# A change to a kernel

A Trainium2 kernel in raw Bass. Each change is traced through the code before it is run; then its result is given, and at the end why.

## The inputs

From the reference program:

~~~python
D_MODEL = 1024
BATCH = 1
SEQ = 1024
DEPTH = 1
CHUNK = 64
Q_BLOCK = 128
HEAD_DIM = 64
N_HEADS_FOX = 8
N_HEADS_DSA = 8
IDX_HEADS = 8
IDX_DIM = 64
TOPK_MAX = 256
ROPE_THETA = 10000.0
N_GROUPS = 4
EXPERTS_PER_GROUP = 8
N_EXPERTS = N_GROUPS * EXPERTS_PER_GROUP
TOP_K_INNER = 2
D_EXPERT = 512
EPS = 1e-6
W_FOX = N_HEADS_FOX * HEAD_DIM
W_DSA = N_HEADS_DSA * HEAD_DIM
IN_SPLITS = (W_FOX, W_FOX, W_FOX, N_HEADS_FOX,
             W_DSA, HEAD_DIM, HEAD_DIM,
             IDX_HEADS * IDX_DIM, IDX_DIM, IDX_HEADS,
             D_MODEL, D_MODEL)
IN_COLS = 3 * W_FOX + N_HEADS_FOX + W_DSA + 2 * HEAD_DIM + IDX_HEADS * IDX_DIM + IDX_DIM + IDX_HEADS + 2 * D_MODEL
POOL_WINDOWS = (2, 4, 8, 16)
POOL_GROUPS = len(POOL_WINDOWS)
POOL_WIDTH = D_MODEL // 2
POOL_GROUP_DIM = POOL_WIDTH // POOL_GROUPS
RNN_WIDTH = D_MODEL
RNN_HEADS = 16
RNN_HEAD_DIM = RNN_WIDTH // RNN_HEADS
RNN_CONV = 4
LRU_C = 8.0
D_FF = 3 * D_MODEL
FFN_CONV = 3
PLE_DIM = 256
N_BRANCH = 2
def setup_inputs(seed=0):
    out = dict(first_inputs(seed))
    for name, value in second_inputs(seed + 1).items():
        if name != "x":
            out[name + "_2"] = value
    return out
def setup_inputs(seed=0):
    import zlib
    import numpy as np
    out = dict(_drawn_inputs(seed))
    spreads = {}
    factors = {'norm1_g': 4.293,
     'b_gate': 8.0,
     'qn_fox': 8.0,
     'kn_fox': 8.0,
     'qn_dsa': 8.0,
     'kn_dsa': 8.0,
     'router_b_grp': 33.189,
     'router_b_exp': 30.842,
     'b_rg_gates_2': 21.748,
     'ffn_conv_b_2': 5.176,
     'g_ple_gate_2': 8.0,
     'g_ple_post_2': 3.818,
     'norm2_g': 3.838,
     'g_mix_pre_2': 2.877,
     'g_mix_post_2': 3.319,
     'pool_scale_2': 3.786,
     'g_ffn_post_2': 3.512}
    for name, (base, spread) in spreads.items():
        noise = np.random.default_rng([zlib.crc32(name.encode()), seed]).standard_normal(out[name].shape)
        drawn = base * np.exp(spread * noise) if base else spread * noise
        out[name] = __import__('jax').numpy.asarray(drawn.astype(out[name].dtype))
    for name, factor in factors.items():
        out[name] = (out[name] * factor).astype(out[name].dtype)
    return out
~~~

## The kernel

This version passes the check below. Parts that the changes do not touch are left out, as marked.

~~~python
from contextlib import ExitStack
import numpy as np
import concourse.bass as bass
from concourse import mybir
F32 = mybir.dt.float32
F32R = mybir.dt.float32r
BF16 = mybir.dt.bfloat16
I32 = mybir.dt.int32
ACT = mybir.ActivationFunctionType
ALU = mybir.AluOpType
AX = mybir.AxisListType
ds = bass.ds
P = 128
D = 1024
T = 1024
KD = D // P
NB = T // P
HALF = 512
# ... lines 19 to 21 left out
EPS = 1e-6
# ... lines 23 to 74 left out
N0 = {}
_at = 0
for _name, _n in ITEMS:
    N0[_name] = _at
# ... lines 79 to 83 left out
def program(nc, A, out):
    alloc = nc.alloc_sbuf_tensor_at
    sems, suffix = {}, ""
    def S(name):
        if name not in sems:
            sems[name] = nc.alloc_semaphore(name=name + suffix)
        return sems[name]
# ... lines 91 to 102 left out
    wraw = alloc("wraw", [P, 2, KD, P], F32, offset=o_raw)
    whi = alloc("whi", [P, 2, KD, P], F32R, offset=o_whi)
    wlo = alloc("wlo", [P, 2, KD, P], F32R, offset=o_wlo)
    Ah = alloc("Ah", [P, KD, T], F32R, offset=o_ah)
    Al = alloc("Al", [P, KD, T], F32R, offset=o_al)
    Bh = alloc("Bh", [P, KD, T], F32R, offset=o_bh)
    Bl = alloc("Bl", [P, KD, T], F32R, offset=o_bl)
    C = alloc("C", [P, KD, T], F32, offset=o_c)
# ... lines 111 to 114 left out
    ident = small("ident", [P, P])
    identb = small("identb", [P, P], BF16)
    causb = small("causb", [P, P], BF16)
    meanD = small("meanD", [P, P])
# ... lines 119 to 122 left out
    MOD = small("MOD", [P, 48])
# ... lines 124 to 126 left out
    eps = small("eps", [P, 1])
# ... lines 128 to 195 left out
    WTOK = small("WTOK", [P, 2, NB])
# ... lines 197 to 216 left out
    G12 = alloc("G12", [P, 2, NB, D], F32, offset=o_bl)
    RG = alloc("RG", [P, KD, T], F32, offset=o_bh)
    UP = alloc("UP", [P, 4, T], F32, offset=o_bl)
    bdr = alloc("bdr", [P, 2, 8, P], F32, offset=o_bl + 16384)
# ... lines 221 to 232 left out
    acc = [nc.alloc_psum_tensor(f"acc{i}", [P, T], F32) for i in range(2)]
    XX = nc.alloc_psum_tensor("XX", [P, T], F32)
    X = [XX[:, i * HALF:(i + 1) * HALF] for i in range(2)]
    Y = nc.alloc_psum_tensor("Y", [P, T], F32)
# ... lines 237 to 247 left out
    w_land = [S("w_land0"), S("w_land1")]
    w_lo, w_used = S("w_lo"), S("w_used")
    acc_free = [S("acc_free0"), S("acc_free1")]
# ... lines 251 to 255 left out
    W2 = A["w_in_2"][0].rearrange("(k p) n -> p k n", p=P)
# ... lines 257 to 263 left out
    landed = {}
# ... lines 265 to 271 left out
    block = stage.enter_context(nc.Block())
    chains = {}
    def chain(e, name):
        if name not in chains:
            chains[name] = Chain(e, S(f"{name}_step"))
        chains[name].e = e
        return chains[name]
    taken = [0, 0]
    def take(r):
        taken[r] += 1
        return taken[r] - 1 or None
    def product_run(pe, n0, n, ih, il, k=KD, k0=0):
# ... lines 284 to 288 left out
    def load(sp, n, r, src, k=KD, m=P, first=False, part=0):
        if not first:
            sp.wait_ge(w_lo, n - 1)
        sp.dma_start(wraw[:, r, 0:k, part:part + m], src).then_inc(w_land[r], 16)
    def load_run(sp, n0, n, src_of, k=KD):
# ... lines 294 to 296 left out
    def split(pool, n, r, land, k=KD, m=P, first=False):
        ch = chain(pool, "pool")
        pool.wait_ge(w_land[r], land)
        if not first:
            pool.wait_ge(w_used, n - 1)
        ch(pool.tensor_tensor(whi[:, r, 0:k, 0:m], wraw[:, r, 0:k, 0:m], one[:, 0:1].unsqueeze(2).broadcast_to([P, k, m]),
                              ALU.mult))
        pool.tensor_tensor(wlo[:, r, 0:k, 0:m], wraw[:, r, 0:k, 0:m], whi[:, r, 0:k, 0:m].bitcast(F32),
                           ALU.subtract).then_inc(w_lo, 1)
    def split_run(pool, n0, n, k=KD):
        ch = chain(pool, "pool")
# ... lines 308 to 312 left out
    def product(pe, n, r, ih, il, k=KD, k0=0, m=P, free=None, ready=None, after=None, ahead=None):
        pe.wait_ge(w_lo, n + 1)
        if free is not None:
            pe.wait_ge(acc_free[r], free)
        for j in range(k):
            if ahead is not None:
                ahead(j)
            if ready is not None:
                pe.wait_ge(ready[0], ready[1] + j + 1)
# ... lines 322 to 329 left out
        last.then_inc(w_used, 1)
# ... lines 331 to 346 left out
    def _(pool):
        ch = chain(pool, "pool")
        for t, v in ((one, 1.0), (eps, EPS), (ident, 0.0), (identb, 0.0), (causb, 0.0), (strict, 1.0), (onesb, 1.0),
                     (meanD, 1.0 / D), (meanH, 0.0)):
            ch(pool.memset(t[:], v))
        ch(pool.memset(meanH[0:HD, 0:HD], 1.0 / HD))
        ch(pool.memset(meanH[HD:P, HD:P], 1.0 / HD))
        for t in (ident, identb):
            ch(pool.affine_select(out=t[:], in_=t[:], compare_op=ALU.not_equal, fill=1.0, base=0,
                                  pattern=[[-1, P]], channel_multiplier=1))
        ch(pool.affine_select(out=causb[:], in_=causb[:], compare_op=ALU.is_ge, fill=NEG, base=0,
                              pattern=[[-1, P]], channel_multiplier=1))
        ch(pool.affine_select(out=strict[:], in_=strict[:], compare_op=ALU.is_gt, fill=0.0, base=0,
                              pattern=[[1, P]], channel_multiplier=-1))
        pool.sem_inc(S("setup"), 1)
    @block.sync
    def _(sp):
# ... lines 364 to 384 left out
        sp.dma_start(tiles(x0T), C[:]).then_inc(S("x0T_st"), 16)
    @block.tensor
    def _(pe):
        pe.wait_ge(S("setup"), 1)
        pe.wait_ge(S("vec_in"), 16 * N_VEC)
        for t, n in enumerate(VROWS):
            last = pe.transpose(X[0][:, t * P:t * P + n], vrows[0:n, t, :], ident[0:n, 0:n])
        last.then_inc(S("setup"), 1)
        pe.wait_ge(S("x_in"), 16 * NB)
        for m in range(KD):
            free = take(m % 2)
            if free is not None:
                pe.wait_ge(acc_free[m % 2], free)
            for b in range(NB):
                last = pe.transpose(acc[m % 2][:, b * P:(b + 1) * P], xrows[:, b, m * P:(m + 1) * P], ident[:])
            last.then_inc(S("xT_ps"), 1)
    @block.scalar
    def _(act):
        ch = chain(act, "act")
        act.wait_ge(S("setup"), 3)
        ch(act.activation(cact[:, 0, :], vec("c", 0, 8), ACT.Sigmoid))
        act.sem_inc(S("setup"), 1)
        for m in range(KD):
            act.wait_ge(S("xT_ps"), m + 1)
            ch(act.activation(C[:, m, :], acc[m % 2][:], ACT.Copy))
            act.sem_inc(acc_free[m % 2], 1)
            act.sem_inc(S("xT_done"), 1)
    @block.vector
    def _(dve):
        ch = chain(dve, "dve")
# ... lines 415 to 429 left out
    def mean_square(tag, src, tmp, wait, summed=0, on_pe=False):
        @block.scalar
        def _(act):
            ch = chain(act, "act")
            act.preload_act_table_set(LN_EXP)
            for m in range(KD):
                wait(act, m)
                if m >= 2:
                    act.wait_ge(S(tag + "_sum"), m - 1)
                ch(act.activation(tmp[:, m % 2, :], src[:, m, :], ACT.Square))
                act.sem_inc(S(tag + "_sq"), 1)
            root(act, tag, tmp[:, 2, :], (tag + "_sum", KD) if on_pe else (tag + "_mean", 1))
        @block.tensor
        def _(pe):
            if not on_pe:
                pe.wait_ge(S(tag + "_sum"), KD)
            for m in range(KD if on_pe else 1):
                if on_pe:
                    pe.wait_ge(S(tag + "_sq"), m + 1)
                add_mean(pe, tmp[:, m % 2 if on_pe else 2, :], m == 0, m == KD - 1 or not on_pe,
                         tag + ("_sum" if on_pe else "_mean"))
        @block.vector
        def _(dve):
            ch = chain(dve, "dve")
            for m in range(KD if on_pe else summed, KD):
                dve.wait_ge(S(tag + "_sq"), m + 1)
                if m == 0:
                    ch(dve.tensor_copy(tmp[:, 2, :], tmp[:, 0, :]))
                else:
                    ch(dve.tensor_tensor(tmp[:, 2, :], tmp[:, 2, :], tmp[:, m % 2, :], ALU.add))
                dve.sem_inc(S(tag + "_sum"), 1)
            newton_step(dve, ch, tag, tmp[:, 2, :], tmp[:, 3, :])
    def add_mean(pe, squares, first, last, done):
        for h in range(2):
            ins = pe.matmul(Y[:, h * HALF:(h + 1) * HALF], meanD[:], squares[:, h * HALF:(h + 1) * HALF],
                            start=first, stop=last)
        ins.then_inc(S(done), 1)
    def root(act, tag, r, mean_done):
        ch = chain(act, "act")
        act.wait_ge(S(mean_done[0]), mean_done[1])
        ch(act.activation(r, Y[:], ACT.Ln, bias=eps[:]))
        ch(act.activation(r, r, ACT.Exp, scale=-0.5))
        act.sem_inc(S(tag + "_root"), 1)
    def newton_step(dve, ch, tag, r, t, to=None):
        dve.wait_ge(S(tag + "_root"), 1)
# ... lines 475 to 480 stand in the diff
        if dve is not None:
            dve.wait_ge(S(tag + "_hi"), m + 1)
            dve.scalar_tensor_tensor(Al[:, m, :], C[:, m, :], gain(m), Ah[:, m, :].bitcast(F32), ALU.mult, ALU.subtract)\
               .then_inc(S(tag + "_lo"), 1)
    def normed(tag, src, rstd, gain, shift, dh, dl, wait, keep=False):
        @block.vector
        def _(dve):
            ch = chain(dve, "dve")
            def scale(m):
                ch(dve.scalar_tensor_tensor(src[:, m, :], src[:, m, :], gain(m), rstd, ALU.mult, ALU.mult))
                dve.sem_inc(S(tag + "_scaled"), 1)
            def low(m):
                dve.wait_ge(S(tag + "_hi"), m + 1)
                if shift is None or keep:
                    low_part = dve.tensor_tensor(dl[:, m, :], src[:, m, :], dh[:, m, :].bitcast(F32), ALU.subtract)
                else:
                    low_part = dve.scalar_tensor_tensor(dl[:, m, :], src[:, m, :], shift(m), dh[:, m, :].bitcast(F32),
                                                        ALU.add, ALU.subtract)
                low_part.then_inc(S(tag + "_lo"), 1)
            wait(dve)
            scale(0)
            scale(1)
            for m in range(KD):
                if m + 2 < KD:
                    scale(m + 2)
                low(m)
        @block.scalar
        def _(act):
            for m in range(KD):
                act.wait_ge(S(tag + "_scaled"), m + 1)
                if keep:
                    chain(act, "act")(act.activation(src[:, m, :], src[:, m, :], ACT.Identity, bias=shift(m)))
                if shift is None or keep:
                    high_part = act.activation(dh[:, m, :], src[:, m, :], ACT.Copy)
                else:
                    high_part = act.activation(dh[:, m, :], src[:, m, :], ACT.Identity, bias=shift(m))
                high_part.then_inc(S(tag + "_hi"), 1)
    N1T = alloc("N1T", [P, 4, T], F32, offset=o_bh)
    mean_square("n1", C, N1T, lambda act, m: act.wait_ge(S("xT_done"), m + 1) if m else act.wait_ge(S("xT_ps"), 8),
                on_pe=True)
    @block.tensor
    def _(pe):
        for q in range(2):
            ada_columns(pe, TT[:, 2 + q, :], X[1][:, (1 - q) * 8:(1 - q) * 8 + 8], q + 1)
    def n1_wait(dve):
        dve.wait_ge(S("x0T_st"), 16)
    normed("n1", C, N1T[:, 2, :], lambda m: gm[:, 0, m:m + 1], lambda m: MOD[:, m:m + 1], Ah, Al, n1_wait)
# ... lines 528 to 531 left out
    def swap_halves(act, dst, src, done):
        for q in range(4):
            act.dma_start(dst[32 * q:32 * q + 32, :], src[32 * (q ^ 1):32 * (q ^ 1) + 32, :]).then_inc(done, 16)
# ... lines 535 to 550 left out
    DOTS_FROM = 4
    def dots_after(tile):
        first = max(0, 2 * (KD * tile - DOTS_FROM))
# ... lines 554 to 583 left out
    def _(pool):
        for n in range(Q0 + 12):
            split(pool, n, n % 2, landed[n], m=HD + 16 if n == 5 else P, first=n < 2)
    @block.tensor
    def _(pe):
# ... lines 589 to 592 left out
        def mean_of(src, bank, done):
# ... lines 594 to 596 left out
            last.then_inc(S(done), 1)
# ... lines 598 to 656 left out
    def _(act):
        ch = chain(act, "act")
        def out_of(n, *parts):
            act.wait_ge(w_used, n + 1)
            for dst, src, func, kw in parts:
                ch(act.activation(dst, src, func, **kw))
            act.sem_inc(acc_free[n % 2], 1)
# ... lines 664 to 713 left out
        def gate(j):
            act.wait_ge(w_used, G0 + j + 1)
# ... lines 716 to 718 left out
            act.sem_inc(acc_free[j % 2], 1)
            act.sem_inc(S("gate_done"), 1)
        def count_above(i):
            act.wait_ge(S("mid"), i + 1)
            for b in BY_ACT:
                ch(act.activation(junk_act[:, 0:SCW[b]], SCb[b], ACT.Sign, bias=bs[:, 2, b - 2:b - 1],
                                  scale=-1.0, accum_out=bs[:, 3, b - 2:b - 1]))
# ... lines 726 to 780 left out
    def _(dve):
        ch = chain(dve, "dve")
# ... lines 783 to 804 left out
        z, e, l, t, fz, before = (FZ[:, k, :, :] for k in (0, 1, 2, 3, 4, 5))
# ... lines 806 to 831 left out
        lo, goal, half_mid, above_hi = (X[1][:, 8 * k:8 * k + 6] for k in range(4))
        low, high, mid, cnt, need, hi, few, many = (bs[:, k, 0:6] for k in range(8))
# ... lines 834 to 906 left out
    def _(sp):
        sp.wait_ge(S("nF_st"), 16)
        sp.wait_ge(w_used, N0["qkd"] + 12)
# ... lines 910 to 924 left out
    def _(pe):
# ... lines 926 to 942 left out
        def turn(u):
            for s in (2 * u, 2 * u + 1):
                pe.wait_ge(S("p_ready"), s + 1)
                for i, (c, n) in enumerate(groups[s]):
                    g = g0[s] + i
                    if g >= 2:
                        pe.wait_ge(S("pt_ready"), g - 1)
                    for m in range(c, c + n):
                        last = pe.transpose(X[g % 2][:, (m - c) * P:(m - c + 1) * P], Pb[s % 6][:, m * P:(m + 1) * P],
                                            ident[:])
                    last.then_inc(S("p_turned"), 1)
# ... lines 954 to 983 left out
    def _(dve):
        ch = chain(dve, "dve")
        def biased(s):
# ... lines 987 to 993 left out
            bias = nFb[(2 * j + s % 2) % 4][:, 0:w] if kind == "fox" else SCb[b]
            ch(dve.tensor_tensor_reduce(Pb[s % 6][:, 0:w], acc[s % 2][:, 0:w], bias, -SCALE, 3e38, ALU.add, ALU.min,
                                        nmax(s)))
            dve.sem_inc(acc_free[s % 2], 1)
# ... lines 998 to 1028 left out
    def _(act):
        ch = chain(act, "act")
# ... lines 1031 to 1035 left out
        def turned(s):
            if s >= 4:
                act.wait_ge(S("pv"), s // 2 - 1)
            for i, (c, n) in enumerate(groups[s]):
                g = g0[s] + i
                act.wait_ge(S("p_turned"), g + 1)
                act.activation(PT[s % 4][:, c:c + n, :], X[g % 2][:, 0:n * P].rearrange("p (a b) -> p a b", b=P),
                               ACT.Copy).then_inc(S("pt_ready"), 1)
        def out_of_bank(u):
# ... lines 1045 to 1048 left out
            act.activation(dst[:, j, cols], Y[:, cols], ACT.Copy).then_inc(S("o_out"), 1)
# ... lines 1050 to 1062 left out
        for j in range(8):
            src = OF if j < 4 else OD
            act.activation(Ah[:, j, :], src[:, j % 4, :], ACT.Copy).then_inc(S("o_hi"), 1)
    @block.vector
    def _(dve):
        ch = chain(dve, "dve")
        for j in range(8):
            dve.wait_ge(S("o_hi"), 8 if j == 4 else j + 1)
            src = OF if j < 4 else OD
            ch(dve.tensor_tensor(Al[:, j, :], src[:, j % 4, :], Ah[:, j, :].bitcast(F32), ALU.subtract))
            dve.sem_inc(S("o_lo"), 1)
    @block.sync
    def _(sp):
# ... lines 1076 to 1092 left out
        sp.dma_start(C[:], tiles(x0T)).then_inc(S("x0T_in"), 16)
        def x1_out(m):
# ... lines 1095 to 1097 left out
            sp.dma_start(x1T[m * P:(m + 1) * P, :], C[:, m, :]).then_inc(S("x1T_st"), 16)
# ... lines 1099 to 1108 left out
        for m in range(KD - 3, KD):
            x1_out(m)
            if m == KD - 2:
                sp.wait_ge(w_used, N0["wout"] + 8)
# ... lines 1113 to 1116 left out
    def _(pool):
        split_run(pool, N0["proj"], 16, k=4)
        split_run(pool, N0["wout"], 8)
# ... lines 1120 to 1158 left out
    def _(dve):
        ch = chain(dve, "dve")
        with dve.Fori(0, 4) as i:
            ch.enter(i, 8)
            for r in range(2):
                m = 2 * i + r
                dve.wait_ge(S(f"gate_in{r}"), i * 32 + 32)
                for g in range(2):
                    dve.wait_ge(w_used, 2 * m + N0["proj"] + g + 1)
                    ch(dve.tensor_tensor(TT[:, 2 * r + g, :], TT[:, 2 * r + g, :], acc[g][:], ALU.mult))
                    dve.sem_inc(acc_free[g], 1)
# ... lines 1170 to 1184 left out
        for m in range(KD):
            dve.wait_ge(w_used, N0["wout"] + m + 1)
            ch(dve.scalar_tensor_tensor(C[:, m, :], acc[m % 2][:], MOD[:, 16 + m:17 + m], C[:, m, :],
                                        ALU.mult, ALU.add))
            dve.sem_inc(acc_free[m % 2], 1)
# ... lines 1190 to 1201 left out
    def _(act):
        ch = chain(act, "act")
        with act.Fori(0, 4) as i:
            for r in range(2):
                m = 2 * i + r
                act.wait_ge(S("merge_sum"), m + 1)
                act.activation(row(Bh, m), TT[:, 2 * r, :], ACT.Copy).then_inc(S("merge_hi"), 1)
        def gained(m):
            act.wait_ge(S("n2_lo"), m + 1)
            act.wait_ge(S("x1T_st"), 16 * (m + 1))
            act.activation(C[:, m, :], C[:, m, :], ACT.Copy, scale=gain2(m)).then_inc(S("n2_gained"), 1)
        act.preload_act_table_set(LN_EXP)
        for m in range(KD):
            if m:
                gained(m - 1)
            if m == KD - 1:
                act.wait_ge(S("shift_row_ps"), 1)
                act.wait_ge(w_used, N0["wout"] + 8)
                act.activation(SHROW[:], XX[:], ACT.Copy).then_inc(S("shift_row"), 1)
# ... lines 1221 to 1224 left out
            act.activation(TT[:, m % 2, :], C[:, m, :], ACT.Square).then_inc(S("n2_sq"), 1)
# ... lines 1226 to 1228 left out
    def _(pe):
        def turn_block(b):
            pe.wait_ge(acc_free[b % 2], take(b % 2))
# ... lines 1232 to 1264 left out
        ch = chain(act, "act")
# ... lines 1266 to 1270 left out
        ch(act.activation(root2, root2, ACT.Exp, scale=-0.5))
# ... lines 1272 to 1280 left out
    def _(dve):
        ch = chain(dve, "dve")
# ... lines 1283 to 1293 left out
        def scaled_row(b):
            dve.wait_ge(S("h2_turned"), b + 1)
            ch(dve.scalar_tensor_tensor(hrow[:, b, :], acc[b % 2][:], root2[:, b:b + 1], SHROW[:], ALU.mult, ALU.add))
            dve.sem_inc(acc_free[b % 2], 1)
# ... lines 1298 to 1305 left out
        top, first, gap, p2, norm, gw = (rS[:, k, :] for k in range(6))
# ... lines 1307 to 1330 left out
        number, taken_by, after, before = (rNt[:, k, :] for k in range(4))
# ... lines 1332 to 1392 left out
    def _(sp):
# ... lines 1394 to 1415 left out
            for q in range(UPS, PIECES):
                sp.wait_ge(S("down_lo"), s * 4 + (q - UPS + 1))
                down_piece(e, q)
        up_after(0)
        end = last_slot(sp)
        with sp.Fori(1, end) as s:
            up_after(s)
            down_of(s)
# ... lines 1424 to 1429 stand in the diff
            pool.indirect_dma_start(Xs[:], None, h2rows, bass.IndirectOffsetOnAxis(ap=IDC[:], axis=0),
                                    bounds_check=T - 1, oob_is_err=False)\
                .then_inc(S("xs_in"), 16)
        pool.wait_ge(S("h2_st"), 16 * NB)
        def scatter(s):
            pool.wait_ge(S("y_out"), s + 2)
            pool.wait_ge(S("slot_dst"), s + 1)
            pool.sem_inc(S("gathers"), 1)
# ... lines 1438 to 1509 left out
    def _(act):
# ... lines 1511 to 1515 left out
        def rows_hi(s):
            act.wait_ge(S("x_turned"), s + 1)
            turned_rows(lambda k, src: act.activation(XTh[:, k, :], src, ACT.Copy).then_inc(S("x_hi"), 1))
        def high_up(s, q, first=False):
# ... lines 1520 to 1522 left out
            act.activation(mhi[:, q, :], mraw[:, q, :], ACT.Copy).then_inc(S("up_hi"), 1)
        def high_down(s, j):
            act.wait_ge(S(f"m_land{UPS + j}"), s * 16 + 16)
            act.wait_ge(S("down_used"), s * 4 + j + 1)
            act.activation(mhi[:, UPS + j, :], mraw[:, UPS + j, :], ACT.Copy).then_inc(S("down_hi"), 1)
        def result(s):
            act.wait_ge(S("down_used"), s * 4 + 8)
            act.wait_ge(S("ys_free"), s + 1)
            act.activation(YO[:], acc[1][:], ACT.Copy).then_inc(S("y_out"), 1)
        def slot(s, first=False, last=False):
# ... lines 1533 to 1536 left out
            act.activation(SG[:], acc[0][:, 0:FE], ACT.Silu).then_inc(S("silu"), 1)
# ... lines 1538 to 1540 left out
            if not first:
                result(s - 1)
            act.wait_ge(S("h_turned"), s + 1)
            act.activation(HTh[:], Y[:, 0:HALF].rearrange("p (m n) -> p m n", m=4), ACT.Copy).then_inc(S("h_hi"), 1)
        act.wait_ge(S("h2_st"), 16 * NB)
        for q in range(UPS):
            high_up(0, q, first=True)
        rows_hi(0)
        end = last_slot(act)
        slot(0, first=True)
        with act.Fori(1, end) as s:
# ... lines 1552 to 1557 stand in the diff
    def _(dve):
        n = slot_count(dve)
        def rows_lo(s):
            dve.wait_ge(S("x_hi"), s * 2 + 2)
            turned_rows(lambda k, src: dve.tensor_tensor(XTl[:, k, :], src, XTh[:, k, :].bitcast(F32), ALU.subtract)
                        .then_inc(S("x_lo"), 1))
        def low_up(s, q):
            dve.wait_ge(S("up_hi"), s * UPS + q + 1)
            dve.tensor_tensor(mlo[:, q, :], mraw[:, q, :], mhi[:, q, :].bitcast(F32), ALU.subtract)\
               .then_inc(S("up_lo"), 1)
        def low_down(s, j):
            q = UPS + j
            dve.wait_ge(S("down_hi"), s * 4 + j + 1)
            dve.tensor_tensor(mlo[:, q, :], mraw[:, q, :], mhi[:, q, :].bitcast(F32), ALU.subtract)\
# ... lines 1572 to 1583 left out
        def slot(s, first=False, last=False):
# ... lines 1585 to 1588 left out
            dve.tensor_tensor(Hm[:], SG[:], acc[0][:, FE:], ALU.mult).then_inc(S("hidden"), 1)
# ... lines 1590 to 1593 left out
            if not first:
                place(s - 1)
            for j in range(4):
                low_down(s, j)
            dve.wait_ge(S("h_hi"), s + 1)
            dve.tensor_tensor(HTl[:], Y[:, 0:HALF].rearrange("p (m n) -> p m n", m=4), HTh[:].bitcast(F32),
                              ALU.subtract).then_inc(S("h_lo"), 1)
        end = last_slot(dve)
        slot(0, first=True)
        with dve.Fori(1, end) as s:
# ... lines 1604 to 1613 stand in the diff
    @block.sync
    def _(sp):
# ... lines 1616 to 1633 stand in the diff
        chain(act, "act")(act.activation(UP[:, g, :], acc[g % 2][:], ACT.Copy))
        act.sem_inc(acc_free[g % 2], 1)
        act.sem_inc(S("u_out"), 1)
# ... lines 1637 to 1646 stand in the diff
        for g in range(2):
            for h in range(2):
                sp.dma_start(bdr[h * HD:(h + 1) * HD, g, :, h * HD:(h + 1) * HD],
                             A["w_rg_gates_2"][0, g].rearrange("(j h) i o -> h i j o", h=2)[h])\
                  .then_inc(S("bd_in"), 16)
        load_run(sp, N0["rx"], 8, in2(512))
        load_run(sp, N0["g2"], 16, in2(2560))
        load_run(sp, N0["rg"], 4, in2(1536))
        for g in range(4):
            n = N0["pw_rg"] + 2 * g
            load(sp, n, 0, A["pool_w_2"][0, g].rearrange("p (a n) -> p a n", a=1), k=1)
            load(sp, n + 1, 1, W2[:, :, 1536 + (4 + g) * P:1536 + (5 + g) * P])
# ... lines 1659 to 1670 stand in the diff
            for r in range(2):
                n = N0["pw_rg"] + 2 * g + r
# ... lines 1673 to 1701 stand in the diff
            act.activation(TT[:, m % 2, :], C[:, m, :], ACT.Square).then_inc(S("n3_sq"), 1)
        for g in range(2):
            raw_out(act, g)
        root(act, "n3", R3, ("n3_mean", 1))
        for g in range(2, 4):
            raw_out(act, g)
# ... lines 1708 to 1724 stand in the diff
                ch(dve.tensor_copy(TT[:, 2, :], TT[:, 0, :]))
            else:
                ch(dve.tensor_tensor(TT[:, 2, :], TT[:, 2, :], TT[:, m % 2, :], ALU.add))
            dve.sem_inc(S("n3_sum"), 1)
        newton_step(dve, ch, "n3", R3, TT[:, 3, :])
    RZ, IN_, LG = RG[:, 2, :], RG[:, 3, :], RG[:, 4, :]
    @block.tensor
    def _(pe):
        product_run(pe, N0["pool"] + 2, 10, Ah, Al)
        with pe.Fori(0, 8) as j:
            product(pe, 2 * j + N0["g2"], 0, Ah, Al, free=j + taken[0])
# ... lines 1736 to 1738 left out
            for g in range(2):
                for h in range(2):
                    o = Y[:, h * HALF:(h + 1) * HALF] if g == 0 else X[h][:]
                    cols = slice(h * HALF, (h + 1) * HALF)
# ... lines 1743 to 1746 left out
            product(pe, 2 * j + N0["g2"] + 1, 1, Ah, Al, free=j + taken[1])
# ... lines 1748 to 1756 left out
    def _(act):
        ch = chain(act, "act")
# ... lines 1759 to 1791 left out
            act.sem_inc(S("mult"), 1)
# ... lines 1793 to 1800 left out
        for j in range(KD):
# ... lines 1802 to 1805 left out
            act.activation(Bh[:, j, :], C[:, j, :], ACT.Copy).then_inc(S("lru_hi"), 1)
            if j < 4:
                act.wait_ge(S("pooled"), j + 1)
                act.activation(Bl2[:, j, :], UP[:, j, :], ACT.Copy).then_inc(S("d_hi"), 1)
    @block.vector
    def _(dve):
        ch = chain(dve, "dve")
# ... lines 1813 to 1828 left out
        for j in range(8):
            r = j % 2
            dve.wait_ge(w_used, N0["rx"] + j + 1)
            x, u = C[:, j, :], TT[:, 2 + r, :]
            ch(dve.tensor_tensor(u, acc[r][:], R3, ALU.mult))
            dve.sem_inc(acc_free[r], 1)
# ... lines 1835 to 1858 left out
        def gate_raw(j, r):
            dve.wait_ge(w_used, 2 * j + N0["g2"] + r + 1)
            dve.wait_ge(S(f"gates2_st{r}"), j * 16 + 16)
            ch(dve.tensor_tensor(TT[:, 2 + r, :], acc[r][:], R3, ALU.mult))
            dve.sem_inc(acc_free[r], 1)
# ... lines 1864 to 1892 left out
        for j in range(KD):
            g = j - 4
            if g >= 0:
                dve.wait_ge(w_used, N0["pw_rg"] + 2 * g + 1)
                ch(dve.tensor_scalar(TT[:, 2, :], acc[0][:], vec("pool_scale_2", g), None, ALU.mult))
                dve.sem_inc(acc_free[0], 1)
# ... lines 1899 to 1903 left out
            dve.wait_ge(w_used, n + 1)
            ch(dve.tensor_tensor(u, acc[r][:], R3, ALU.mult))
            dve.sem_inc(acc_free[r], 1)
# ... lines 1907 to 1919 left out
    def _(sp):
# ... lines 1921 to 1939 left out
        sp.wait_ge(w_used, N0["mix"] + 16)
        sp.wait_ge(S("x2T_st"), 16 * KD)
        sp.dma_start(RG[:], tiles(x2T)).then_inc(S("x2T_in"), 16)
    @block.gpsimd
    def _(pool):
        ch = chain(pool, "pool")
        with pool.Fori(0, 8) as i:
            ch.enter(i, 2)
            for r in range(2):
                split(pool, N0["mix"] + 2 * i + r, r, i * 16 + landed[N0["mix"] + r], (4, 8)[r])
            ch.leave(8)
        split_run(pool, N0["wo"], 8)
    @block.tensor
    def _(pe):
        pe.wait_ge(S("py_lo"), 4)
        product(pe, N0["mix"], 0, Bl, Bl2, 4, free=take(0))
        product(pe, N0["mix"] + 1, 1, Bh, Cl, free=take(1), ready=(S("lru_lo"), 0))
        with pe.Fori(0, 7) as m:
            product(pe, 2 * m + N0["mix"] + 2, 0, Bl, Bl2, 4, free=m + taken[0])
            product(pe, 2 * m + N0["mix"] + 3, 1, Bh, Cl, free=m + taken[1])
        taken[0] += 7
        taken[1] += 7
        product(pe, N0["wo"], 0, Ah, Al, free=take(0), ready=(S("merged"), 0))
        product(pe, N0["wo"] + 1, 1, Ah, Al, free=take(1))
        product_run(pe, N0["wo"] + 2, 6, Ah, Al)
    @block.vector
    def _(dve):
        ch = chain(dve, "dve")
        with dve.Fori(0, 4) as i:
            ch.enter(i, 8)
            for r in range(2):
                m = 2 * i + r
                dve.wait_ge(S(f"gate_in{r}"), i * 32 + 32)
                for g in range(2):
                    dve.wait_ge(w_used, 2 * m + N0["mix"] + g + 1)
                    ch(dve.tensor_tensor(TT[:, 2 * r + g, :], TT[:, 2 * r + g, :], acc[g][:], ALU.mult))
                    dve.sem_inc(acc_free[g], 1)
# ... lines 1977 to 1983 left out
    def _(act):
        ch = chain(act, "act")
        with act.Fori(0, 4) as i:
            for r in range(2):
                m = 2 * i + r
                act.wait_ge(S("merge_sum"), m + 1)
                act.activation(row(Ah, m), TT[:, 2 * r, :], ACT.Copy).then_inc(S("merge_hi"), 1)
    def after_product(tag, n0, gain, residual_in, stored, result, *split):
        def copied(act, m):
            act.wait_ge(w_used, n0 + m + 1)
            ch = chain(act, "act")
            ch(act.activation(C[:, m, :], acc[m % 2][:], ACT.Copy))
            act.sem_inc(acc_free[m % 2], 1)
        mean_square(tag, C, TT, copied)
        finish(tag, gain, residual_in, stored, result, *split)
    def finish(tag, gain, residual_in, stored, result, next_weights, split_as=None, split_gain=None):
        @block.vector
        def _(dve):
            ch = chain(dve, "dve")
            dve.wait_ge(S(residual_in), 16)
            for m in range(KD + 1):
                if m < KD:
                    ch(dve.scalar_tensor_tensor(C[:, m, :], C[:, m, :], vec(gain, m), TT[:, 2, :], ALU.mult, ALU.mult))
                    ch(dve.tensor_tensor(C[:, m, :], C[:, m, :], RG[:, m, :], ALU.add))
                    dve.sem_inc(S(tag + "_added"), 1)
                if m and split_as:
                    split_rows(split_as, m - 1, dve=dve, gain=split_gain)
        @block.sync
        def _(sp):
            next_weights(sp)
            for m in range(KD):
                sp.wait_ge(S(tag + "_added"), m + 1)
                sp.dma_start(result[m * P:(m + 1) * P, :], C[:, m, :]).then_inc(S(stored), 16)
# ... lines 2017 to 2023 left out
    def _(act):
        for m in range(KD):
            act.wait_ge(S("n4_added"), m + 1)
            split_rows("n5", m, act=act, gain=gain5)
            if m >= 2:
                act.wait_ge(S("n5_sum"), m - 1)
            act.activation(TT[:, m % 2, :], C[:, m, :], ACT.Square).then_inc(S("n5_sq"), 1)
        root(act, "n5", R5, ("n5_sum", KD))
    @block.tensor
    def _(pe):
        def after(j):
            pe.wait_ge(S("n5_sq"), j + 1)
            add_mean(pe, TT[:, j % 2, :], j == 0, j == KD - 1, "n5_sum")
        product(pe, N0["ffn0"], 0, Ah, Al, free=take(0), ready=(S("n5_lo"), 0), after=after)
    CH = D_FF // D
    p_banks = (XX, Y)
    for c in range(CH):
        n0 = N0[f"ffn{c}"]
        @block.sync
        def _(sp):
# ... lines 2044 to 2048 left out
            else:
                for m in range(KD):
                    load(sp, n0 + 16 + m, m % 2, WDN[:, c * KD:(c + 1) * KD, m * P:(m + 1) * P])
                    if m == 1:
                        sp.wait_ge(w_used, n0 + 16)
# ... lines 2054 to 2056 left out
                for t in range(2):
                    sp.wait_ge(w_lo, N0["plep"] + t - 1)
                    sp.dma_start(wraw[:, t, :, :].rearrange("p (k m) n -> p k (m n)", k=2),
                                 WPP[:, :, t * HALF:(t + 1) * HALF]).then_inc(w_land[t], 16)
                load_run(sp, N0["pleg"], 8, lambda m: WPG[:, :, ds(m * P, P)])
        @block.gpsimd
        def _(pool):
            split_run(pool, n0, 24)
        @block.tensor
        def _(pe):
            if c == 0:
                product(pe, n0 + 1, 1, Ah, Al, free=take(1))
                product_run(pe, n0 + 2, 14, Ah, Al)
            else:
                product_run(pe, n0, 16, Ah, Al)
            product(pe, n0 + 16, 0, Bh, Bl, free=take(0), ready=(S("hid_lo"), 8 * c))
            if c == CH - 1:
                pe.wait_ge(S("p_in"), 16)
                for k in range(2):
                    for b in range(NB):
                        last = pe.transpose(p_banks[k][:, b * P:(b + 1) * P], PR[:, b, k * P:(k + 1) * P], ident[:])
                    last.then_inc(S("p_turned"), 1)
            product(pe, n0 + 17, 1, Bh, Bl, free=take(1))
            product_run(pe, n0 + 18, 6, Bh, Bl)
        @block.vector
        def _(dve):
# ... lines 2083 to 2085 left out
            with dve.Fori(0, 4) as i:
                ch.enter(i, 14)
                for r in range(2):
                    j = 2 * i + r
                    g, u = TT[:, 2 * r, :], TT[:, 1, :]
                    dve.wait_ge(w_used, 2 * j + n0 + 1)
                    ch(dve.tensor_tensor(u, acc[0][:], R5, ALU.mult))
                    dve.sem_inc(acc_free[0], 1)
# ... lines 2094 to 2100 left out
                    dve.wait_ge(w_used, 2 * j + n0 + 2)
                    ch(dve.tensor_tensor(u, acc[1][:], R5, ALU.mult))
                    dve.sem_inc(acc_free[1], 1)
# ... lines 2104 to 2112 left out
            if c < CH - 1:
                with dve.Fori(0, 4) as i:
                    ch.enter(i, 2)
                    for r in range(2):
                        m = 2 * i + r
                        dve.wait_ge(w_used, m + n0 + 17)
# ... lines 2119 to 2122 left out
                        dve.sem_inc(acc_free[r], 1)
                    ch.leave(4)
            else:
                for m in range(KD):
                    dve.wait_ge(w_used, m + n0 + 17)
                    ch(dve.tensor_tensor(C[:, m, :], acc[m % 2][:], C[:, m, :], ALU.add))
                    dve.sem_inc(acc_free[m % 2], 1)
# ... lines 2130 to 2143 left out
        def _(act):
            ch = chain(act, "act")
            with act.Fori(0, 4) as i:
                ch.enter(i, 2)
                for r in range(2):
                    j = 2 * i + r
                    act.wait_ge(S("conv"), j + 8 * c + 1)
                    ch(act.activation(TT[:, 2 * r, :], TT[:, 2 * r, :], ACT.Gelu_apprx_tanh))
                    act.sem_inc(S("gelu"), 1)
                    act.wait_ge(S("hid"), j + 8 * c + 1)
                    act.activation(row(Bh, j), TT[:, 2 * r, :], ACT.Copy).then_inc(S("hid_hi"), 1)
                ch.leave(4)
# ... lines 2156 to 2162 left out
    def _(pool):
        split(pool, N0["plep"], 0, landed[N0["plep"]])
        pool.wait_ge(S("n6_sum"), KD)
        split(pool, N0["plep"] + 1, 1, landed[N0["plep"] + 1])
        split_run(pool, N0["pleg"], 8)
    @block.tensor
    def _(pe):
# ... lines 2170 to 2172 left out
        def turn(m):
            pe.wait_ge(S("result"), m + 1)
            if m >= 2:
                pe.wait_ge(S("out_row"), m - 1)
            for b in range(NB):
                last = pe.transpose(p_banks[m % 2][:, b * P:(b + 1) * P], C[:, m, b * P:(b + 1) * P], ident[:])
            last.then_inc(S("out_turned"), 1)
# ... lines 2180 to 2210 left out
        ch = chain(act, "act")
# ... lines 2212 to 2260 left out
        ch = chain(dve, "dve")
# ... lines 2262 to 2317 left out
    def _(sp):
        for m in range(KD):
            sp.wait_ge(S("out_row"), m + 1)
            sp.dma_start(OUT[:, :, m * P:(m + 1) * P], rows_out(m).rearrange("p (b n) -> p b n", b=NB))\
              .then_inc(S(f"out_st{m % 4}"), 16)
        for r in range(4):
            sp.wait_ge(S(f"out_st{r}"), 32)
# ... lines 2325 to 2356 left out
~~~

## The check

Each version is built for the chip and then run in the instruction-level simulator with its race detector on. The run must end, and the outputs must be finite and agree with the reference within bounds. A version can fail by a data race, a semaphore race, a deadlock, NaN or inf, wrong values, a read of memory that it has not written, or a refusal by the build. The simulator fills memory that was never written with NaN and refuses most reads of bytes that still belong to an earlier tile. The race detector takes semaphore waits and drains, with what follows from them, as order. Queue order serves between TensorE's matmuls and transposes, except in the row-tile case below; on another engine it does not order a compute instruction's write after an earlier compute instruction's read, whatever the distance. It also counts as data races, when nothing orders them, two engines on one PSUM bank and 32-partition quadrant, reads included; two matmuls from different row tiles of one tiling mode into one bank and quadrant; and two Pool instructions in which different Q7 cores both read or both write the same 16 partitions, the cores being counted from each operand's start partition. A wait on an engine's compute instruction covers its earlier compute instructions. Most reads of SBUF or PSUM bytes last written under another tensor's name are refused, padding included.

## Change 1, to the kernel above

~~~diff
--- before.py
+++ after.py
@@ -475,6 +475,41 @@
         ch(dve.scalar_tensor_tensor(t, r, -0.5, r, ALU.mult, ALU.mult))
         ch(dve.scalar_tensor_tensor(t, Y[:], EPS, t, ALU.add, ALU.mult))
         ch(dve.scalar_tensor_tensor(r if to is None else to, t, 1.5, r, ALU.add, ALU.mult))
+    def tokens(h):
+        return slice(h * HALF, (h + 1) * HALF)
+    def product_half(pe, r, h, ih, il, done, ready=None, after=None, hi=whi, lo=wlo):
+        for j in range(KD):
+            if ready is not None:
+                pe.wait_ge(ready[0], ready[1] + j + 1)
+            o = acc[r][:, tokens(h)]
+            pe.matmul(o, hi[:, r, j, :], ih[:, j, tokens(h)], start=(j == 0), stop=False)
+            pe.matmul(o, hi[:, r, j, :], il[:, j, tokens(h)], start=False, stop=False)
+            last = pe.matmul(o, lo[:, r, j, :], ih[:, j, tokens(h)], start=False, stop=(j == KD - 1))
+            if after is not None and j < KD - 1:
+                after(j)
+        last.then_inc(done, 1)
+        if after is not None:
+            after(KD - 1)
+    def mean_half(pe, h, squares, first, last, done):
+        pe.matmul(Y[:, tokens(h)], meanD[:], squares[:, tokens(h)], start=first, stop=last).then_inc(done, 1)
+    def root_half(act, tag, r, h, mean):
+        ch = chain(act, "act")
+        act.wait_ge(S(tag + "_mean"), mean)
+        ch(act.activation(r[:, tokens(h)], Y[:, tokens(h)], ACT.Ln, bias=eps[:]))
+        ch(act.activation(r[:, tokens(h)], r[:, tokens(h)], ACT.Exp, scale=-0.5))
+        act.sem_inc(S(tag + "_root"), 1)
+    def newton_half(dve, ch, tag, r, t, h):
+        r, t, y = r[:, tokens(h)], t[:, tokens(h)], Y[:, tokens(h)]
+        dve.wait_ge(S(tag + "_root"), h + 1)
+        ch(dve.scalar_tensor_tensor(t, r, -0.5, r, ALU.mult, ALU.mult))
+        ch(dve.scalar_tensor_tensor(t, y, EPS, t, ALU.add, ALU.mult))
+        ch(dve.scalar_tensor_tensor(r, t, 1.5, r, ALU.add, ALU.mult))
+    def high_half(act, tag, m, h, gain):
+        act.activation(Ah[:, m, tokens(h)], C[:, m, tokens(h)], ACT.Copy, scale=gain(m)).then_inc(S(tag + "_hi"), 1)
+    def low_half(dve, tag, m, h, gain):
+        dve.wait_ge(S(tag + "_hi"), KD * h + m + 1)
+        dve.scalar_tensor_tensor(Al[:, m, tokens(h)], C[:, m, tokens(h)], gain(m), Ah[:, m, tokens(h)].bitcast(F32),
+                                 ALU.mult, ALU.subtract).then_inc(S(tag + "_lo"), 1)
     def split_rows(tag, m, act=None, dve=None, gain=None):
         if act is not None:
             act.activation(Ah[:, m, :], C[:, m, :], ACT.Copy, scale=gain(m)).then_inc(S(tag + "_hi"), 1)
@@ -1424,6 +1459,8 @@
         down_of(end)
         sp.wait_ge(S("up_lo"), end * UPS + UPS)
         sp.dma_start(RG[:], tiles(x1T)).then_inc(S("x1T_in"), 16)
+        for j in range(2):
+            load(sp, N0["pool"] + j, j, W2[:, :, j * P:(j + 1) * P])
     @block.gpsimd
     def _(pool):
         def gather():
@@ -1552,6 +1589,9 @@
             slot(s)
         slot(end, last=True)
         result(end)
+        for j in range(2):
+            act.wait_ge(w_land[j], landed[N0["pool"] + j])
+            act.activation(whi[:, j, :, :], wraw[:, j, :, :], ACT.Copy).then_inc(S("first_hi"), 1)
         act.wait_ge(S("ys_free"), n + 1)
         act.sem_inc(S("experts_done"), 1)
     @block.vector
@@ -1604,10 +1644,13 @@
             slot(s)
         slot(end, last=True)
         place(end)
+        for j in range(2):
+            dve.wait_ge(S("first_hi"), j + 1)
+            dve.tensor_tensor(wlo[:, j, :, :], wraw[:, j, :, :], whi[:, j, :, :].bitcast(F32), ALU.subtract)\
+               .then_inc(w_lo, 1)
     def sum_rows(dve, b):
         ch = chain(dve, "dve")
-        dve.wait_ge(S(f"y_in{b}"), 16)
-        ch(dve.tensor_scalar(G12[:, 0, b, :], G12[:, 0, b, :], WTOK[:, 0, b:b + 1], None, ALU.mult))
+        dve.wait_ge(S("y_scaled"), b + 1)
         ch(dve.scalar_tensor_tensor(G12[:, 0, b, :], G12[:, 1, b, :], WTOK[:, 1, b:b + 1], G12[:, 0, b, :],
                                     ALU.mult, ALU.add))
         dve.sem_inc(S("y_sum"), 1)
@@ -1616,18 +1659,25 @@
         sp.wait_ge(S("experts_done"), 1)
         for b in range(NB):
             sp.dma_start(G12[:, :, b, :], ys.rearrange("(k b p) n -> b p k n", k=2, p=P)[b]).then_inc(S(f"y_in{b}"), 16)
+    def scale_rows(act, b):
+        act.wait_ge(S(f"y_in{b}"), 16)
+        act.activation(G12[:, 0, b, :], G12[:, 0, b, :], ACT.Copy, scale=WTOK[:, 0, b:b + 1]).then_inc(S("y_scaled"), 1)
+    @block.scalar
+    def _(act):
+        for b in range(3):
+            scale_rows(act, b)
     @block.vector
     def _(dve):
         for b in range(3):
             sum_rows(dve, b)
     stage.close()
-    lasting = [n for n in sems if n.startswith(("w_", "acc_free", "y_in")) or n in ("x1T_in", "y_sum", "act_step", "dve_step", "pool_step")]
+    lasting = [n for n in sems if n.startswith(("w_", "acc_free", "y_in")) or n in ("x1T_in", "y_sum", "y_scaled", "act_step", "dve_step", "pool_step")]
     nc.clear_and_free_semaphores([sems[n] for n in sems if n not in lasting])
     nc.all_engine_barrier()
     sems, suffix = {n: sems[n] for n in lasting}, "_b2"
     stage = ExitStack()
     block = stage.enter_context(nc.Block())
-    turn_banks = (acc[1], XX)
+    turn_banks = (X[0], X[1], Y[:, 0:HALF], Y[:, HALF:])
     gain3 = lambda m: vec("g_mix_pre_2", m)
     def raw_out(act, g):
         act.wait_ge(w_used, N0["pool"] + g + 1)
@@ -1637,10 +1687,10 @@
     @block.sync
     def _(sp):
         in2 = lambda c0: lambda j: W2[:, :, ds(j * P + c0, P)]
-        for j in range(4):
+        for j in range(2, 4):
             load(sp, N0["pool"] + j, j % 2, W2[:, :, j * P:(j + 1) * P])
         for m in range(KD):
-            sp.wait_ge(S("x2_done"), m + 1)
+            sp.wait_ge(S("x2_done"), KD + m + 1)
             sp.dma_start(x2T[m * P:(m + 1) * P, :], C[:, m, :]).then_inc(S("x2T_st"), 16)
         sp.dma_start(pfix[:].rearrange("p g n -> p (g n)"), A["pool_fix"].broadcast_to([P, 64])).then_inc(S("fix_in"), 16)
         sp.wait_ge(S("bd_zero"), 1)
@@ -1659,12 +1709,11 @@
     @block.gpsimd
     def _(pool):
         ch = chain(pool, "pool")
-        for j in range(4):
+        pool.wait_ge(S("y_turned"), 2 * KD)
+        ch(pool.memset(bdr[:], 0.0))
+        pool.sem_inc(S("bd_zero"), 1)
+        for j in range(2, 4):
             split(pool, N0["pool"] + j, j % 2, landed[N0["pool"] + j])
-            if j == 1:
-                pool.wait_ge(S("y_turned"), KD)
-                ch(pool.memset(bdr[:], 0.0))
-                pool.sem_inc(S("bd_zero"), 1)
         for name, n in (("rx", 8), ("g2", 16), ("rg", 4)):
             split_run(pool, N0[name], n)
         for g in range(4):
@@ -1673,29 +1722,47 @@
                 split(pool, n, r, landed[n], (1, KD)[r])
     @block.tensor
     def _(pe):
-        def turn(m):
-            if m >= 2:
-                pe.wait_ge(S("x2_done"), m - 1)
-            for b in range(NB):
-                last = pe.transpose(turn_banks[m % 2][:, b * P:(b + 1) * P], G12[:, 0, b, m * P:(m + 1) * P], ident[:])
+        def turn(h, m):
+            i = KD * h + m
+            if i >= 4:
+                pe.wait_ge(S("x2_done"), i - 3)
+            for b in range(4):
+                last = pe.transpose(turn_banks[i % 4][:, b * P:(b + 1) * P],
+                                    G12[:, 0, 4 * h + b, m * P:(m + 1) * P], ident[:])
             last.then_inc(S("y_turned"), 1)
-        def ahead(j):
-            if j + 2 < KD:
-                turn(j + 2)
-        pe.wait_ge(S("y_sum"), NB)
-        turn(0)
-        turn(1)
-        product(pe, N0["pool"], 0, Ah, Al, free=take(0), ready=(S("n3_lo"), 0), ahead=ahead)
-        product(pe, N0["pool"] + 1, 1, Ah, Al, free=take(1))
+        def turns_ahead(h):
+            def after(j):
+                if j + 4 < KD:
+                    turn(h, j + 4)
+            return after
+        def next_turns(j):
+            if 2 <= j < 6:
+                if j == 2:
+                    pe.wait_ge(S("y_sum"), NB)
+                turn(1, j - 2)
+        pe.wait_ge(S("y_sum"), NB // 2)
+        for m in range(4):
+            turn(0, m)
+        for r in range(2):
+            pe.wait_ge(w_lo, N0["pool"] + r + 1)
+            pe.wait_ge(acc_free[r], take(r))
+        product_half(pe, 0, 0, Ah, Al, S("pool_half"), (S("n3_lo"), 0), turns_ahead(0))
+        product_half(pe, 1, 0, Ah, Al, S("pool_half"), None, next_turns)
+        product_half(pe, 0, 1, Ah, Al, w_used, (S("n3_lo"), KD), turns_ahead(1))
+        product_half(pe, 1, 1, Ah, Al, w_used)
         pe.wait_ge(S("n3_sum"), KD)
         add_mean(pe, TT[:, 2, :], True, True, "n3_mean")
     @block.scalar
     def _(act):
         ch = chain(act, "act")
         act.preload_act_table_set(LN_EXP)
-        for m in range(KD):
-            act.wait_ge(S("x2_done"), m + 1)
-            split_rows("n3", m, act=act, gain=gain3)
+        scale_rows(act, 3)
+        for h in range(2):
+            for m in range(KD):
+                act.wait_ge(S("x2_done"), KD * h + m + 1)
+                high_half(act, "n3", m, h, gain3)
+                if h == 0 and m in (0, 2, 4, 5):
+                    scale_rows(act, 4 + (m + 1) // 2)
         for m in range(KD):
             if m >= 2:
                 act.wait_ge(S("n3_sum"), m - 1)
@@ -1708,17 +1775,20 @@
     @block.vector
     def _(dve):
         ch = chain(dve, "dve")
-        for b in range(3, NB):
-            sum_rows(dve, b)
+        sum_rows(dve, 3)
         dve.wait_ge(S("x1T_in"), 16)
-        for m in range(KD + 1):
-            if m < KD:
-                dve.wait_ge(S("y_turned"), m + 1)
-                ch(dve.scalar_tensor_tensor(C[:, m, :], turn_banks[m % 2][:], MOD[:, 40 + m:41 + m], RG[:, m, :],
-                                            ALU.mult, ALU.add))
-                dve.sem_inc(S("x2_done"), 1)
-            if m:
-                split_rows("n3", m - 1, dve=dve, gain=gain3)
+        for h in range(2):
+            for m in range(KD + 1):
+                if m < KD:
+                    i = KD * h + m
+                    dve.wait_ge(S("y_turned"), i + 1)
+                    ch(dve.scalar_tensor_tensor(C[:, m, tokens(h)], turn_banks[i % 4][:], MOD[:, 40 + m:41 + m],
+                                                RG[:, m, tokens(h)], ALU.mult, ALU.add))
+                    dve.sem_inc(S("x2_done"), 1)
+                if m:
+                    low_half(dve, "n3", m - 1, h, gain3)
+                if h == 0 and m in (1, 3, 5, 6):
+                    sum_rows(dve, 4 + m // 2)
         for m in range(KD):
             dve.wait_ge(S("n3_sq"), m + 1)
             if m == 0:
~~~

### Trace

1. Inventory, in diff order.
 - Helpers `tokens`, `product_half`, `mean_half`, `root_half`, `newton_half`, `high_half`, `low_half` are added. The printed code calls only `tokens`, `product_half`, `high_half` and `low_half`.
 - Expert-stage sync: loads of `pool+0` and `pool+1` into `wraw[:,0]` and `wraw[:,1]`.
 - Expert-stage scalar: writes `whi`, increments `first_hi`. Vector: writes `wlo`, increments `w_lo`.
 - `sum_rows` waits on `y_scaled`; `scale_rows` on ScalarE scales `G12[:,0,b]`; `y_scaled` joins `lasting`.
 - `turn_banks` becomes four one-bank pieces of XX and Y.
 - Sync loads only `pool+2` and `pool+3`; x2T stores wait for `KD+m+1`.
 - Pool: the `bdr` memset moves first with `y_turned` 16; splits start at 2.
 - PE, ACT and DVE: the turns, the C writes, the high and low splits and the first two products run by token half.

2. Weight bookkeeping. `load` for `n=N0["pool"]` waits `w_lo >= n-1`, so the split of n-2, last reader of `wraw[:,0]`, is done; the second waits `n` for slot 1. ACT waits `w_land[j]` at `landed[...]`, then writes `whi`; DVE waits `first_hi` j+1, reads `wraw` and `whi`, and adds one to `w_lo` each. `w_lo` becomes pool+2, as two Pool splits would have made it. `landed` is not filled by `load`, so moving the calls changes no target. DVE's increments and Pool's later ones are separated by the block end and `all_engine_barrier()`, and `w_` names are lasting. The counts close.

3. Do those early writes hit live expert data? `mraw`, `mhi`, `mlo`, `Xs`, `YO` and the other expert buffers are allocated in left-out lines. The load follows `up_lo >= end*UPS+UPS`, while down pieces may still be in use. The `whi` writes follow `result(end)`, which waits `down_used` `end*4+8`, but precede the final `ys_free` wait. An overlay of `wraw` on a down piece, or of `whi` on `YO`, would race. The addresses are not printed, so this remains a risk without a finding.

4. Slots in block 2. Sync load `pool+2` waits `w_lo >= pool+1`, already true, and the readers of `wraw[:,0]` ended before the barrier. Pool's split of `pool+2` waits `w_used >= pool+1`, split 3 waits `pool+2`. PE increments `w_used` once in each of the two h=1 calls, giving pool+1 and pool+2. Each comes after that r's h=0 matmuls too, since PE matmuls complete in order. `whi` slot 0 is thus released only after both halves. `take(r)` is called once per r, as before.

5. PSUM. `acc[r][:, tokens(h)]` is 512 fp32, one bank, so each half's `start=(j == 0)` clears only its own bank, and the interleaved transposes go to XX and Y banks. The Trainium skill's PSUM page says the clear covers the whole 2 KiB bank of the output, and no open group shares one here. Turn i waits `x2_done >= i-3`: turn 4 needs 1 (item 0, bank 0), turn 8 needs 5 (item 4), turn 15 needs 12 (item 11, same bank as 15). DVE reads bank `i%4` after `y_turned` i+1. `add_mean` into Y follows `n3_sum >= KD`, later than all x2 reads.

6. Does C overwrite unread rows of `G12`? `G12` is 64 KiB from `o_bl`; the `o_c` value is not printed. In the adjacent layout, `G12[:,1,b]` is exactly `C[:,b,:]`. On DVE at h=0, rows 0..3 are summed before any C write. After m=1 comes sum 4, after m=3 sum 5, after m=5 sum 6, after m=6 sum 7. C[4], C[5], C[6], C[7] are written at m=4, 5, 6, 7, each later than its own sum and through `ch`. Even this overlay is safe, and no G12 byte is read after being written as C.

7. Scaling order. ACT at h=0 runs `scale_rows(4 + (m+1)//2)` at m=0,2,4,5: rows 4,5,6,7. DVE's sum 4 waits `y_scaled` 5, given after `x2_done` 1; sum 5 after `x2_done` 3, issued before m=3 ends; sum 6 after 5; sum 7 after 6. DVE has already produced 2, 4, 6 and 7 at those points, so no cycle forms. Rows 0..2 are scaled in the first block and row 3 first in the second; `y_in*` and `y_scaled` survive the clear. A [P,1] scale in an ACT Copy is legal, and `.then_inc` marks completion of the in-place write.

8. PE by hand. `y_sum` 4, turns 0..3. Product (0,h0): j=0 needs `n3_lo` 1, produced in DVE's m=1 trip with turns 0 and 1 done; then turn 4, and so on to turn 7 after j=3. j=7 needs `n3_lo` 8, made in DVE's trip m=8, after all eight sums. Product (1,h0) rereads the ready rows; after j=2 it waits `y_sum` 8, already met, and turns 8..11. Product (0,h1): j=0 needs `n3_lo` 9, DVE trip m=1 with turns 8 and 9 present. After j=0 turn 12 needs `x2_done` 9; after j=3 turn 15. j=7 needs 16. Everything advances.

9. Split operands. `high_half` waits `x2_done` `KD*h+m+1`, raised after the chained C write; `low_half` waits `n3_hi` with the same index. The second half's C, Ah and Al writes touch columns 512..1023, disjoint from what PE reads for h=0. The square pass on ACT comes after `x2_done` 16. Sync stores full C rows only at `KD+m+1`, when both halves of row m exist.

10. Reuse of G12 by `bdr` and `UP`. `bdr` is 8 KiB from `o_bl+16384`, over `G12[:,0,4..5]`; its memset waits `y_turned` 16, behind every sum and transpose. The old threshold KD would have been too low here; the new one covers it. `UP` rows are written by `raw_out` after `w_used` pool+1, whose matmul follows turn 15 on PE. `bd_zero` comes from Pool without depending on sync's later work, so moving the memset first makes no cycle.

11. Weighing. Every printed count, bank and overlay traced above closes. The riskiest printed access is the C write over a possible `G12[:,1,4..7]`, closed by `if h == 0 and m in (1, 3, 5, 6)`. What remains is the early use of `wraw`/`whi`/`wlo` against expert buffers at unprinted addresses; a failure there would be a data race. The forecast is a pass.

Verdict before the run: it passes the check (chance of passing: 77 in 100).

### Result

The version passed the check.

## Why change 1 passed

A near version failed with a data race:

~~~text
RaceCondition: Single-core race (core 0)
WRITE(C_56) without proper synchronization with prior op WRITE(G12_160) that updates y_in7 to 16, but this WRITE only waited on y_in7 >= 0. The prior op is SDMA packets on HWDGE queue of SP (qSPDynamicHW) engines 0,1,2,3,4,5,6,7,8,9,10,11,12,13,14,15 (#862 on engine 0).
Prior Instruction I-12632 :  SP DMACopy out=[dt.float32@G12_160_set+7168:[[16384, 128], [8192, 2], [1, 1024]]] in=[dt.float32@ys_set+917504:[[1024, 128], [1048576, 2], [1, 1024]]] queue=qSPDynamicHW mode=Copy oob_is_err=True cce_op=AluOpType.bypass single_packet=False ant_dge_precooked=True  update:S[y_in7]+=16
[cut]
~~~

From that version to this one:

~~~diff
--- before.py
+++ after.py
@@ -1762,6 +1762,6 @@
                 act.wait_ge(S("x2_done"), KD * h + m + 1)
                 high_half(act, "n3", m, h, gain3)
-                if h == 0 and m % 2 == 0:
-                    scale_rows(act, 4 + m // 2)
+                if h == 0 and m in (0, 2, 4, 5):
+                    scale_rows(act, 4 + (m + 1) // 2)
         for m in range(KD):
             if m >= 2:
@@ -1788,5 +1788,5 @@
                 if m:
                     low_half(dve, "n3", m - 1, h, gain3)
-                if h == 0 and m % 2 and m < KD:
+                if h == 0 and m in (1, 3, 5, 6):
                     sum_rows(dve, 4 + m // 2)
         for m in range(KD):
~~~

The weakest place is DVE's first-half write of `C[:, m, tokens(h)]` over `G12` rows not yet summed. `G12` is 64 KiB per partition from `o_bl`, the upper half being `G12[:, 1, ...]`. The address of `C` is not printed. The message shows the overlap: `C_56` meets `G12_160`, whose DMA for b=7 writes elements 7168..8191 and 15360..16383. With `C` likely adjacent to `Bl`, `G12[:, 1, 7]` lies exactly on `C[:, 7, :]`.

The near version summed under `if h == 0 and m % 2 and m < KD`: rows 4, 5, 6, 7 after the C writes of m = 1, 3, 5, 7. At m=7, C row 7 was therefore written before `sum_rows(dve, 7)`, the route by which DVE learns of `y_in7`. Hence "only waited on y_in7 >= 0".

This version uses `m in (1, 3, 5, 6)`: row 7 is summed at m=6, and the chained write at m=7 follows it. The order comes through `S(f"y_in{b}")` on ACT, then `y_scaled`, then the sum. ACT's `m in (0, 2, 4, 5)` scales row 7 after `x2_done` 6, which DVE reaches before its sum at m=6, so no cycle forms.

The deciding rule is in the message: a write over a DMA's destination must wait for that DMA.

On a chip. No chip run of this version is shown, and a pass in the simulator leaves that open.

The trace in hindsight. The forecast was right, and step 6 decided it: it took the overlay of `G12[:,1,b]` on `C[:,b,:]` as possible, and placed sums 4, 5, 6, 7 after m = 1, 3, 5, 6, ahead of the C writes at m = 4, 5, 6, 7. The message later confirmed that C and G12 overlap.

Recounted: `turn` 15 waits `x2_done` 12; `bdr` is 8 KiB over rows 4 and 5; `y_turned` reaches 16.

Step 3 rested on left-out addresses for the expert buffers, and step 6 on an assumed `o_c`. The pass settles, for the simulator, that the early `wraw`, `whi` and `wlo` writes do not race.

To carry over. When interleaving the summing of landed rows with writes to a buffer that may share their bytes, list for each row the trip that last reads it and the trip that first overwrites it, and check the last row separately, including the landing wait it carries.
